# A change to a kernel

A Trainium2 kernel in raw Bass. Each change is traced through the code before it is run; then its result is given, and at the end why.

## The inputs

From the reference program:

~~~python
D_MODEL = 1024
BATCH = 1
SEQ = 256
DEPTH = 2
CHUNK = 64
EPS = 1e-6
F32 = jnp.float32
SC_WIDTH = 512
SC_KERNEL = 3
SSM_D_INNER = 1024
SSM_HEAD_DIM = 64
SSM_HEADS = SSM_D_INNER // SSM_HEAD_DIM
SSM_GROUPS = 4
SSM_STATE = 128
SSM_CONV = 4
SSM_CONV_DIM = SSM_D_INNER + 2 * SSM_GROUPS * SSM_STATE
GM_WIDTH = 512
GM_GROUPS = 4
GM_BLOCK = 128
GM_GROUP_DIM = GM_WIDTH // GM_GROUPS
POOL_WIDTH = 512
POOL_WINDOWS = (2, 4, 8, 16)
POOL_GROUP = POOL_WIDTH // len(POOL_WINDOWS)
N_BRANCH = 4
IN_A = 3 * SC_WIDTH
IN_B = SSM_D_INNER + SSM_CONV_DIM + SSM_HEADS
IN_C = 2 * GM_WIDTH
IN_D = POOL_WIDTH
IN_TOTAL = IN_A + IN_B + IN_C + IN_D
D_FF = 2816
N_EXPERTS = 8
TOP_K = 2
D_FF_EXPERT = 3584
N_DENSE = (DEPTH + 1) // 2
N_MOE = DEPTH // 2
kernel_name = "hybrid_parallel_gated_mixers_moe"
~~~

The reference program's inputs, by name, type and shape:

~~~text
x: float32 [1, 256, 1024]
norm1_g: float32 [2, 1024]
w_in: float32 [2, 1024, 6160]
w_gate: float32 [2, 1024, 4096]
sc_conv_w: float32 [2, 3, 512]
ssm_conv_w: float32 [2, 4, 2048]
ssm_conv_b: float32 [2, 2048]
ssm_dt_bias: float32 [2, 16]
ssm_a_log: float32 [2, 16]
ssm_d: float32 [2, 16]
ssm_norm_g: float32 [2, 1024]
gm_ln_g: float32 [2, 512]
gm_ln_b: float32 [2, 512]
gm_ws: float32 [2, 4, 128, 128]
gm_bias: float32 [2, 4, 128]
pool_map: float32 [2, 4, 128, 128]
pool_scale: float32 [2, 512]
w_br_a: float32 [2, 512, 1024]
w_br_b: float32 [2, 1024, 1024]
w_br_c: float32 [2, 512, 1024]
w_br_d: float32 [2, 512, 1024]
w_out: float32 [2, 1024, 1024]
norm2_g: float32 [2, 1024]
ffn_wg: float32 [1, 1024, 2816]
ffn_wu: float32 [1, 1024, 2816]
ffn_wd: float32 [1, 2816, 1024]
router_w: float32 [1, 1024, 8]
moe_wg: float32 [1, 8, 1024, 3584]
moe_wu: float32 [1, 8, 1024, 3584]
moe_wd: float32 [1, 8, 3584, 1024]
final_g: float32 [1024]
~~~

## The kernel

This version passes the check below. Parts that the changes do not touch are left out, as marked.

~~~python
from contextlib import ExitStack
import numpy as np
import concourse.bass as bass
from concourse import mybir
D = 1024
SEQ = 256
DEPTH = 2
P = 128
KT = D // P
TT = SEQ // P
UNIT = 2048
BLOCKS = UNIT // P
EPS = 1e-6
HEADS, HEAD_DIM, GROUPS = 16, 64, 4
# ... lines 15 to 23 left out
RING = 3
AHEAD = 2
XBC, GU, GV, PD, A_H, A_B, A_C, ZB = 0, 16, 20, 24, 28, 32, 36, 40
N_PROJ = 48
# ... lines 28 to 33 stand in the diff
EARLY_UNITS = 3 * STEPS
B_UNITS = KT * KT // BLOCKS
OUT_UNITS = KT * KT // BLOCKS
U_EARLY = IN_UNITS
U_GB = U_EARLY + EARLY_UNITS
U_PB = U_GB + B_UNITS
U_OUT = U_PB + B_UNITS
MIX_UNITS = U_OUT + OUT_UNITS
# ... lines 42 to 69 left out
def trunk(nc, x_in, par_in, con_in, fin_in, mix_w, ff_w, moe_w, out, rows, made):
    f32, f32r, i32, u32 = mybir.dt.float32, mybir.dt.float32r, mybir.dt.int32, mybir.dt.uint32
    ACT, ALU, AX = mybir.ActivationFunctionType, mybir.AluOpType, mybir.AxisListType
    ds = bass.ds
    ctx = ExitStack()
    with ctx:
        def sb(name, shape, dt=f32):
            return ctx.enter_context(nc.sbuf_tensor(name, shape, dt))
        def sem(name):
            return ctx.enter_context(nc.semaphore(name))
        with nc.sbuf_tensor("weight_raw_r", [P, RING, UNIT], f32r) as raw_r:
            pass
        raw = sb("weight_raw", [P, RING, UNIT])
        hi = sb("weight_hi", [P, RING, UNIT], f32r)
        lo = sb("weight_lo", [P, RING, UNIT], f32r)
# ... lines 85 to 92 stand in the diff
        with nc.sbuf_tensor("pool_tmp", [P, 24, SEQ], f32) as pool_tmp:
# ... lines 94 to 96 left out
        with nc.sbuf_tensor("tmp", [P, 16, SEQ], f32) as tmp:
            pass
        yb_pair = sb("yb_pair", [P, 8, 2, SEQ], f32r)
        yb_hi, yb_lo = yb_pair[:, :, 0, :], yb_pair[:, :, 1, :]
        par = sb("par", [P, N_PAR])
        con = sb("con", [P, N_CON])
# ... lines 103 to 114 stand in the diff
        zeros = sb("zeros", [P, 512])
        ints = sb("ints", [P, 32], i32)
        PS = ctx.enter_context(nc.psum_tensor("psum", [P, 8, 512], f32))
        def bank(b, n=1):
            return PS[:, b:b + n, :].rearrange("p b n -> p (b n)")
        def tiles(ap, n=SEQ):
            return ap.rearrange("p (t n) -> p t n", n=n)
        def flat(ap):
            return ap.rearrange("p t n -> p (t n)")
# ... lines 124 to 126 left out
        def C_(name, i=0, n=None):
            a, b = CON[name]
            return con[:, a + i:(b if n is None else a + i + n)]
# ... lines 130 to 132 left out
        dec0 = tiles(flat(proj[:, 36:40, :]))
        dec1 = tiles(scr[:, 0:512], P)
# ... lines 135 to 140 stand in the diff
        rstd_pair = rstd_row[:].rearrange("p (a n) -> p a n", a=1).broadcast_to([P, 2, SEQ])
# ... lines 142 to 146 left out
        def spread_rows(n):
            return bank(4 + n // 2)[:, (n % 2) * SEQ:(n % 2 + 1) * SEQ]
# ... lines 149 to 153 left out
        pick_g = tiles(flat(proj[:, 44:45, :]), P)
        x_tok, x_gain = (flat(t).rearrange("p (t c) -> p t c", t=TT) for t in (sq, h))
# ... lines 156 to 161 left out
        made_id = ints[:, 12:16]
        pickT = y_hi[:, 11, :]
        ssq, pre = small[:, 7, :, 0:2], small[:, 8, :, 0:1]
        std, rstd = small[:, 9, :, 0:1], small[:, 10, :, 0:1]
        gate_col = small[:, 11, 0, 0:1]
# ... lines 167 to 176 stand in the diff
        route = par[:, 0:1536]
        NT = EXPERTS
# ... lines 179 to 184 left out
        logit, top, comb, chosen, slot = (table(TT, NT) for _ in range(5))
        place_f, g1, g2 = table(TT, NT), table(TT, 1), table(TT, 1)
# ... lines 187 to 192 left out
        made_f = table(4)
# ... lines 194 to 199 left out
        def lo_e(v):
# ... lines 201 to 207 stand in the diff
        def hi_free(v, item):
# ... lines 209 to 215 left out
        first_landed = [sem(f"first_landed{i}") for i in range(2)]
# ... lines 217 to 232 stand in the diff
        MOE_U = MIX_UNITS + FF_UNITS + MIX_UNITS
        def base_of(layer):
            return layer * (MIX_UNITS + FF_UNITS)
        def last_split(layer, u):
# ... lines 237 to 242 stand in the diff
        def _(sp):
            def load(src, first, j, i=0):
# ... lines 245 to 321 left out
        def _(act):
# ... lines 323 to 329 left out
            def used(u):
                act.wait_ge(unit_used, RING + u + 1)
# ... lines 332 to 340 left out
            def norm_std(n):
                act.wait_ge(S["norm_sum"], n + 1)
                A(rstd_row[:], sums_bank(n), ACT.Sqrt, bias=C_("eps"), scale=1.0 / D).then_inc(S["std_done"], 1)
# ... lines 344 to 350 stand in the diff
                A(hi_e(v), raw_e(v), ACT.Copy).then_inc(hi_done, 1)
            def mixer_unit(layer, u, behind_split=None):
# ... lines 353 to 365 left out
                elif u == U_V + 1:
# ... lines 367 to 369 left out
                    act.wait_ge(*win(layer, U_V))
                    A(flat(proj[:, GU:GU + 4, :]), flat(proj[:, GU:GU + 4, :]), ACT.Gelu_apprx_tanh).then_inc(S["gelu_done"], 1)
                elif u < IN_UNITS:
# ... lines 373 to 379 stand in the diff
                    step, part = divmod(u - U_EARLY, 3)
                    if part == 1:
# ... lines 382 to 387 left out
                elif u < U_PB:
                    n, part = divmod(u - U_GB, 2)
                    if part == 1:
# ... lines 391 to 394 left out
                        used(b + u)
                        A(gate_b[:, 1, cols(n)], bank(2 * n + 1), ACT.Sigmoid).then_inc(S["gate_b_done"], 1)
# ... lines 397 to 403 stand in the diff
            def stage(name, layer):
# ... lines 405 to 440 left out
                elif kind == "seg":
                    n_before = 2 * (GROUPS * layer + g)
                    for n in range(4):
                        if n % 2 == 0:
                            act.wait_ge(S["clamped"], n_before + n // 2 + 1)
                        A(dec0[:, n, P:], spread_rows(n)[:, P:], ACT.Exp, bias=run_cols[:, 2, 4 * g + n:4 * g + n + 1])
                    A(flat(dec1), flat(dec1), ACT.Exp)
# ... lines 448 to 457 stand in the diff
                        if half == 0:
                            act.wait_ge(S["early_added"], TT * STEPS * (layer + 1))
                        A(yb_hi[:, 4 * half:4 * half + 4, :], y_b[:, 4 * half:4 * half + 4, :], ACT.Copy).then_inc(S["yb_hi"], 1)
            def half_unit(u, part):
                some = slice(part * HALF, (part + 1) * HALF)
# ... lines 463 to 465 left out
            for layer in range(DEPTH):
# ... lines 467 to 494 left out
                if layer == 0:
# ... lines 496 to 519 left out
                    with act.Fori(0, FF_STEPS - 2) as i:
# ... lines 521 to 531 stand in the diff
                    split_e(v + AHEAD_E, item)
            def body(item, final):
                v = 4
                for c in range(CHUNKS):
# ... lines 536 to 542 left out
                    if ahead:
# ... lines 544 to 546 left out
                        for _ in range(2):
# ... lines 548 to 554 stand in the diff
                act.wait_ge(made_stored, 16 * (item + 1))
                if final:
                    act.wait_ge(S["gate_col"], 1)
# ... lines 558 to 571 left out
            def tokens_kept(half):
                for t in range(TT):
                    A(x_tok[:, t, 512 * half:512 * half + 512], bank(4 + 2 * t + half), ACT.Copy).then_inc(S["x_tok_done"], 1)
# ... lines 575 to 581 left out
# ... lines 582 to 596 stand in the diff
            split_e(6)
# ... lines 598 to 620 left out
        def _(dve):
            V = nc.vector
            dve_n = [0]
            def link(ins):
                dve_n[0] += 1
                ins.then_inc(dve_order, 1)
                dve.wait_ge(dve_order, dve_n[0])
# ... lines 628 to 631 left out
            def rest(out_, whole, hi_part, signal):
                V.tensor_tensor(out_, whole, hi_part.bitcast(f32), ALU.subtract).then_inc(signal, 1)
# ... lines 634 to 639 left out
            def norm_row(n):
                dve.wait_ge(S["std_done"], n + 1)
                V.reciprocal(rstd_row[:], rstd_row[:]).then_inc(S["rstd_row"], 1)
                dve.wait_ge(S["rstd_row"], n + 1)
# ... lines 644 to 650 stand in the diff
# ... lines 651 to 656 left out
            def evacuated(layer, u):
                dve.wait_ge(unit_used, RING + base_of(layer) + u + 1)
                scaled(flat(proj[:, 2 * u:2 * u + 2, :]), u).then_inc(S["first_evac"], 1)
            def split_e(v, item=0):
                dve.wait_ge(hi_done, MOE_U + v + item * ITEM_UNITS + 1)
# ... lines 662 to 668 stand in the diff
# ... lines 669 to 680 left out
                if u == 2:
                    norm_row(2 * layer)
                    normed(layer)
                    for early in range(FIRST - 1):
# ... lines 685 to 690 stand in the diff
# ... lines 691 to 734 left out
                    last = V.tensor_scalar(h[:, k, :], x[:, k, :], C_("moe_gain", k, 1), None, ALU.mult)
# ... lines 736 to 738 left out
            def stage(name, layer):
# ... lines 740 to 806 left out
                    V.tensor_tensor(flat(u_), flat(u_), flat(v_), ALU.mult).then_inc(S["yc_f"], 1)
# ... lines 808 to 836 left out
                elif kind == "score":
# ... lines 838 to 841 left out
                    last.then_inc(S["score_done"], 1)
                elif kind == "rows":
                    dve.wait_ge(S["rows_hi"], layer + 1)
# ... lines 845 to 851 stand in the diff
# ... lines 852 to 861 left out
                elif kind == "y_sq":
                    dve.wait_ge(S["yz_done"], GROUPS * (layer + 1))
                    link(V.tensor_tensor(flat(y_sq), flat(y_b), flat(y_b), ALU.mult))
                    pairs = y_sq.rearrange("p (g t) n -> p g t n", t=2)
# ... lines 866 to 880 stand in the diff
                        four = slice(4 * half, 4 * half + 4)
                        dve.wait_ge(S["yb_hi"], 2 * layer + half + 1)
                        rest(yb_lo[:, four, :], y_b[:, four, :], yb_hi[:, four, :], S["yb_lo"])
            u_, v_, pd = (proj[:, n:n + 4, :] for n in (GU, GV, PD))
            def half_unit(u, part):
                some = slice(part * HALF, (part + 1) * HALF)
# ... lines 887 to 890 left out
            for layer in range(DEPTH):
# ... lines 892 to 900 left out
                if layer == 0:
# ... lines 902 to 909 stand in the diff
# ... lines 910 to 983 left out
# ... lines 984 to 1008 stand in the diff
                gate = (g1, g2)[n][:, t, :]
                V.scalar_tensor_tensor(x_tok[:, t, :], (rows_sb, x_gain)[n][:, t, :], gate, x_tok[:, t, :], ALU.mult, ALU.add)\
# ... lines 1011 to 1017 left out
            def body(item, final):
                v = 4
                for c in range(CHUNKS):
# ... lines 1021 to 1030 left out
                    if ahead:
                        for _ in range(2):
                            split_ahead(v, item, final)
                            v += 1
# ... lines 1035 to 1041 stand in the diff
                            picks(item + 1)
                        else:
                            for t in range(TT):
                                last = V.tensor_scalar(pick_g[:, t, :], C_("iota"), item_slot[:, t, ds(item, 1)],
                                                       item_gate[:, t, ds(item, 1)], ALU.is_equal, ALU.mult)
# ... lines 1047 to 1049 left out
                        V.tensor_copy(row_id, bank(7)[:, SEQ:SEQ + 1]).then_inc(S["id_done"], 1)
# ... lines 1051 to 1053 left out
                        V.tensor_reduce(gate_col, bank(7)[:, 0:SEQ], AX.X, ALU.add).then_inc(S["gate_col"], 1)
                    if c == 1 and final:
                        dve.wait_ge(S["made_f"], 1)
                        V.tensor_copy(made_id, made_f).then_inc(S["made_id"], 1)
# ... lines 1058 to 1063 left out
                    for _ in range(2):
                        split_ahead(v, item, final)
# ... lines 1066 to 1077 stand in the diff
            link(V.tensor_scalar(count[:, 0:1], count[:, 0:1], 1.0, None, ALU.max))
            link(V.tensor_scalar(cum, count, float(P) + 0.5, None, ALU.is_gt))
            link(V.scalar_tensor_tensor(blocks_e, count, 0.5, cum, ALU.is_gt, ALU.add))
            link(V.tensor_tensor_scan(cum, C_("ones", 0, NT), blocks_e, 0.0, ALU.mult, ALU.add))
# ... lines 1082 to 1085 left out
            V.tensor_tensor(one_hot, C_("experts").rearrange("p (a b) -> p a b", a=1).broadcast_to([P, MAX_ITEMS, NT]),
# ... lines 1087 to 1092 stand in the diff
            dve.wait_ge(unit_used, RING + MOE_U + 4)
# ... lines 1094 to 1129 left out
            V.tensor_scalar(x_gain[:, 1, :], x_gain[:, 1, :], rstd[:, 1, :], None, ALU.mult).then_inc(S["rstd_done"], 1)
        @block.gpsimd
        def _(gp):
            G = nc.gpsimd
            gp_n = [0]
            def link(ins):
                gp_n[0] += 1
                ins.then_inc(gp_order, 1)
                gp.wait_ge(gp_order, gp_n[0])
# ... lines 1139 to 1183 left out
                G.tensor_tensor(flat(a_b), flat(a_b), flat(a_c), ALU.mult).then_inc(S["ya_f"], 1)
                if layer == 0:
                    squares_added(2 * layer + 1)
            gp.wait_ge(S["m_lo"], PAIRS * DEPTH)
            G.memset(ys, 0.0).then_inc(S["zeros_done"], 1)
# ... lines 1189 to 1194 stand in the diff
                gp.dma_start(rows[t * P:(t + 1) * P, :], rows_sb[:, t, :]).then_inc(rows_stored, 16)
            gp.wait_ge(S["items_done"], 1)
# ... lines 1197 to 1222 left out
            link(G.tensor_scalar(base_e[:, 0:1], cum[:, NT - 1:NT], float(P), None, ALU.mult))
# ... lines 1224 to 1230 stand in the diff
                gp.sem_inc(S["rows_asked"], 1)
                gp.indirect_dma_start(xs, None, rows, bass.IndirectOffsetOnAxis(ap=row_id.bitcast(u32), axis=0)).then_inc(rows_landed, 16)
            gp.wait_ge(made_stored, 16 * (last_item + 1))
            gp.wait_ge(S["made_id"], 1)
            gp.sem_inc(S["rows_asked"], 1)
# ... lines 1236 to 1240 left out
        def _(pe):
            def mm(o, a, b_, start, stop, **k):
                return nc.tensor.matmul(o, a, b_, start=start, stop=stop, skip_group_check=True, **k)
# ... lines 1244 to 1252 left out
            def tile_pair(b_out, first, j, ready=None, early=KT, a=(h_hi, h_lo), between=None):
# ... lines 1254 to 1256 left out
                for n, (t, ks) in enumerate(parts):
                    for k in ks:
                        if ready and t == 0 and k % 2 == 0:
                            pe.wait_ge(ready[0], ready[1] + k // 2 + 1)
                        last = product(bank(b_out)[:, t * SEQ:(t + 1) * SEQ], (first + j) % RING, KT * t + k,
                                       a[0][:, k, :], a[1][:, k, :], k == 0 and (early == KT or t == 0), k == KT - 1)
# ... lines 1263 to 1281 stand in the diff
                for k in (0, 1, KT - 2, KT - 1):
# ... lines 1283 to 1298 left out
            def early_unit(layer, u):
                step, part = divmod(u - U_EARLY, 3)
# ... lines 1301 to 1307 stand in the diff
                else:
# ... lines 1309 to 1320 left out
                        last = nc.tensor.transpose(bank(4 + k // 2)[:, at:at + P], merged[:, t, k * P:(k + 1) * P], C_("ident"))
# ... lines 1322 to 1332 left out
            def mixer_unit(layer, u):
# ... lines 1334 to 1336 left out
                if u in (U_V, U_V + 1):
# ... lines 1338 to 1343 stand in the diff
                    xg = (yb_hi, yb_lo)
                    if u >= FIRST:
                        tile_pair(u % 4, b, u, (S["h_lo_done"], PAIRS * layer) if u == FIRST else None)
# ... lines 1347 to 1353 left out
                elif u < U_PB:
                    n, part = divmod(u - U_GB, 2)
# ... lines 1356 to 1358 left out
                        pe.wait_ge(S["early_added"], TT * STEPS * (layer + 1))
# ... lines 1360 to 1367 stand in the diff
                else:
# ... lines 1369 to 1395 left out
                        last = nc.tensor.transpose(bank(4 + 2 * t + k // 4)[:, (k % 4) * P:(k % 4 + 1) * P], x[:, k, t * P:(t + 1) * P], C_("ident"))
# ... lines 1397 to 1406 left out
            def stage(name, layer):
# ... lines 1408 to 1467 left out
                elif kind == "seg":
                    pe.wait_ge(S["run_rows"], layer + 1)
# ... lines 1470 to 1476 stand in the diff
                    if layer or g:
                        pe.wait_ge(S["y_done"], GROUPS * layer + g)
# ... lines 1479 to 1484 left out
                    last.then_inc(S["y_ps"], 1)
# ... lines 1486 to 1498 stand in the diff
            for _ in range(8):
# ... lines 1500 to 1552 left out
            mm(bank(0)[:, 64 + EXPERTS:64 + TT * EXPERTS], C_("ones"), chosen[:, 0:EXPERTS], False, True).then_inc(S["pos_ps"], 1)
            mm(bank(1)[:, 64:64 + TT * EXPERTS], C_("ones"), chosen, True, True).then_inc(S["pos_ps"], 1)
# ... lines 1555 to 1563 stand in the diff
                    last = mm(o, xg_lo[:, kk, :], hi_e(v)[:, w], False, kk == KT - 1)
                last.then_inc(unit_used, 1)
# ... lines 1566 to 1576 left out
            def gather(item):
                pe.wait_ge(rows_landed, 16 * item)
                for half in range(2):
                    for k in range(4 * half, 4 * half + 4):
                        last = nc.tensor.transpose(bank(2 + half)[:, (k % 4) * P:(k % 4 + 1) * P], xs[:, k * P:(k + 1) * P], C_("ident"))
                    last.then_inc(S["gather_ps"], 1)
# ... lines 1583 to 1599 stand in the diff
                mm(o, pickT[:, one], ys_hi[:, half], True, False)
                return mm(o, pickT[:, one], ys_lo[:, half], False, True)
            def body(item, final):
                v = 4
                for c in range(CHUNKS):
                    ahead = not (final and c == CHUNKS - 1)
# ... lines 1606 to 1616 stand in the diff
                        up(bank(5), v + 3, 1, item)
# ... lines 1618 to 1626 left out
                            last = nc.tensor.transpose(bank(7)[:, t * P:(t + 1) * P], pick_g[:, t, :], C_("ident"))
# ... lines 1628 to 1638 left out
            def turn_hidden(item, c):
                pe.wait_ge(S["eh_done"], item * CHUNKS + c + 1)
                for f in range(4):
                    last = nc.tensor.transpose(bank(6)[:, f * P:(f + 1) * P], ff_h[:, f * P:(f + 1) * P], C_("ident"))
# ... lines 1643 to 1653 stand in the diff
# ... lines 1654 to 1679 left out
    early = [(gate[:, n], q[name][layer]) for n, name in ((0, "w_br_a"), (2, "w_br_c"), (3, "w_br_d"))]
# ... lines 1681 to 1693 left out
    def up(w):
        return w.reshape(EXPERTS, 2, 4, P, CHUNKS, CHUNK_F).transpose(0, 4, 1, 3, 2, 5).reshape(EXPERTS, CHUNKS, 2, P, UNIT)
# ... lines 1696 to 1708 left out
    parts = [per_channel(q["norm1_g"][layer]), per_channel(q["norm2_g"][layer]), per_channel(q["sc_conv_w"][layer]),
             per_channel(q["ssm_conv_w"][layer]), per_channel(q["ssm_conv_b"][layer]), rows(q["ssm_dt_bias"][layer]),
             rows(q["ssm_a_log"][layer]), per_channel(np.repeat(q["ssm_d"][layer], HEAD_DIM)), per_channel(q["ssm_norm_g"][layer]),
             per_channel(q["gm_ln_g"][layer]), per_channel(q["gm_ln_b"][layer]), per_channel(q["pool_scale"][layer]), w_dt,
             q["gm_ws"][layer].transpose(2, 0, 1).reshape(P, -1), rows(q["gm_bias"][layer]),
             q["pool_map"][layer].transpose(1, 0, 2).reshape(P, -1)]
# ... lines 1715 to 1720 left out
    parts = [f(np.eye(P)), f(r[:, None] <= r[None, :]), f(np.ones((P, P))), f(r[:, None] > r[None, :]), wide(r + 1), wide(inv),
             wide(np.arange(EXPERTS)), wide(np.repeat(np.arange(MAX_ITEMS), EXPERTS)), wide([EPS]), f(np.stack([r, r + P], 1)), per_channel(q["norm2_g"][DEPTH - 1]),
             q["router_w"][0].reshape(KT, P, EXPERTS).transpose(1, 0, 2).reshape(P, -1)]
# ... lines 1724 to 1741 left out
    rows = nc.dram_tensor("token_rows", (SEQ, D), mybir.dt.float32, kind="Internal").ap()
# ... lines 1743 to 1746 left out
~~~

## The check

Each version is built for the chip and then run in the instruction-level simulator with its race detector on. The run must end, and the outputs must be finite and agree with the reference within bounds. A version can fail by a data race, a semaphore race, a deadlock, NaN or inf, wrong values, a read of memory that it has not written, or a refusal by the build. The simulator fills memory that was never written with NaN and refuses most reads of bytes that still belong to an earlier tile.

## Change 1, to the kernel above

~~~diff
--- before.py
+++ after.py
@@ -28,6 +28,7 @@
 IN_UNITS = N_PROJ // 2
 FIRST = 4
 U_V = GV // 2
+PAIRED = 16
 EARLY = ("a", "c", "d")
 HALVES = D // 512
 STEPS = HALVES * len(EARLY)
@@ -85,8 +86,8 @@
         x = sb("x", [P, KT, SEQ])
         with nc.sbuf_tensor("first_raw", [P, 2, UNIT], f32) as first_raw:
             pass
-        h_hi = sb("h_hi", [P, KT, SEQ], f32r)
-        h_lo = sb("h_lo", [P, KT, SEQ], f32r)
+        h_pair = sb("h_pair", [P, KT, 2, SEQ], f32r)
+        h_hi, h_lo = h_pair[:, :, 0, :], h_pair[:, :, 1, :]
         with nc.sbuf_tensor("proj_r", [P, N_PROJ, SEQ], f32r) as proj_r:
             pass
         proj = sb("proj", [P, N_PROJ, SEQ])
@@ -103,12 +104,13 @@
         scr = sb("scr", [P, 1024])
         small = sb("small", [P, 12, 2, HEADS])
         da = sb("da", [P, TT, 3 * HEADS])
-        run_rows = sb("run_rows", [3 * HEADS, SEQ], f32r)
-        of_head = sb("of_head", [3 * HEADS, HEADS], f32r)
+        run_rows = sb("run_rows", [P, SEQ], f32r)
+        of_head = sb("of_head", [P, HEADS], f32r)
         run_cols = sb("run_cols", [P, 3, HEADS])
         ones_r = sb("ones_r", [P, P], f32r)
         of_quarter = sb("of_quarter", [P, HEADS])
         tok_r = sb("tok_r", [P, TT, 2], f32r)
+        top_row = sb("top_row", [P, 1])
         stat = sb("stat", [P, 2 * GROUPS])
         row = sb("row", [P, SEQ])
         rstd_row = sb("rstd_row", [P, SEQ])
@@ -135,6 +137,7 @@
         merged, gate_b = (flat(proj[:, n:n + 8, :]).rearrange("p (t c) -> p t c", t=TT) for n in (16, 24))
         y_b = proj[:, ZB:ZB + 8, :]
         y_sq = proj[:, 8:16, :]
+        y_std = scr[:, 0:SEQ]
         vT, v_dev = (tiles(flat(tmp[:, n:n + 4, :]), 512) for n in (8, 12))
         v_sum, v_less, v_var, v_dev_std = (tiles(stat[:, n:n + TT], 1) for n in (0, 2, 4, 6))
         sums_a, sums_b, pooled = pool_tmp[:, 0:4, :], pool_tmp[:, 12:16, :], pool_tmp[:, 20:24, :]
@@ -167,10 +170,11 @@
         spill = tiles(flat(proj[:, 40:48, :]), 512)
         hid_hi, hid_lo = y_hi[:, 0:2, :], y_lo[:, 0:2, :]
         last_hi, last_lo = y_hi[:, 2:4, :], y_lo[:, 2:4, :]
-        tok_hi, tok_lo = (yb_pair[:, n:n + 4, :, :].rearrange("p (t k) a n -> p t (k a n)", t=TT) for n in (0, 4))
         xg_hi, xg_lo = (tiles(flat(t[:, 0:4, :]), P) for t in (y_hi, y_lo))
         hT_hi, hT_lo = (tiles(flat(t[:, 4:6, :]), P) for t in (y_hi, y_lo))
         end_hi, end_lo = (tiles(flat(t[:, 0:2, :]), P) for t in (y_hi, y_lo))
+        first_parts = [(b, range(2 * n, 2 * n + 2)) for n, b in enumerate((2, 3, 6, 7))]
+        item_parts = [(2 + n, range(4 * n, 4 * n + 4)) for n in range(2)]
         def turned(final, c):
             return (end_hi, end_lo) if final and c == CHUNKS - 1 else (hT_hi, hT_lo)
         pick = tiles(flat(y_hi[:, 6:7, :]), P)
@@ -201,7 +205,7 @@
             n = v % RAW_E
             if n < RING:
                 return flat(proj_r[:, 8 * n:8 * n + 8, :])
-            return raw_r[:, n - RING, :] if n < 2 * RING else flat(h_hi[:])
+            return raw_r[:, n - RING, :] if n < 2 * RING else h_pair[:, 0:4, :, :].rearrange("p k a n -> p (k a n)")
         def hi_e(v):
             n = v % HI_E
             return (hi, lo)[n % 2][:, n // 2, :]
@@ -217,16 +221,16 @@
         dve_order, gp_order = sem("dve_order"), sem("gp_order")
         S = {n: sem(n) for n in (
             "sq_done", "sq_added", "norm_sum", "std_done", "rstd_row", "x_sum", "first_hi", "first_lo", "xg_hi_done", "xg_lo_done", "h_done", "h_hi_done", "h_lo_done", "first_evac", "dt_sum", "dt_row", "dt_raw",
-            "win_done", "gelu_done", "ws_sum", "v_less", "v_dev", "v_std", "v_norm",
+            "win_half", "win_done", "gelu_done", "ws_sum", "v_less", "v_dev", "v_std", "v_norm",
             "ws_masked", "s_done", "pooled", "pool_out", "a_sc", "a_exp", "da_done", "dt_w", "dt_ln", "conv_acc", "conv_done",
-            "z_done", "xs_T", "xdt_done", "cb_ps", "cb_done", "rows_ps", "rows_hi", "run_rows", "seg_done", "clamped", "dec_exp", "score_done", "y_ps",
-            "y_done", "yz_done", "yb_sq_added", "yb_sum", "yb_std", "yb_diag", "yb_rstd", "ya_f", "ya_hi", "ya_lo", "yc_f",
+            "z_done", "xs_T", "xdt_done", "cb_ps", "cb_done", "rows_ps", "rows_blank", "rows_hi", "run_rows", "seg_done", "clamped", "dec_exp", "score_done", "y_ps",
+            "y_done", "yz_done", "yb_sq_added", "yb_sum", "yb_std", "yb_recip", "yb_rstd", "ya_f", "ya_hi", "ya_lo", "yc_f",
             "yc_hi", "yc_lo", "yd_f", "yd_hi", "yd_lo", "yb_f", "yb_hi", "yb_lo", "early_ps", "gate_done", "early_added", "late_ps", "gate_b_done", "merge_done", "mT_ps",
             "m_hi", "m_lo", "half_copied", "g_scaled", "silu_done", "hid_done",
             "ff_bank", "y_bank", "x_added", "xg_done", "xT_ps", "x_tok_done", "ssq_done", "pre_done",
             "tok_std", "rstd_done", "router_ps", "gap_exp", "gap_in", "sel_done",
             "pos_ps", "items_done", "tables_done", "zeros_done",
-            "tok_hi_done", "tok_lo_done", "pick_done", "pick_g_done", "gather_ps", "rows_done", "id_ps", "id_done", "rows_asked", "made_f", "made_id", "pickT_ps", "gate_col",
+            "pick_done", "pick_g_done", "gather_ps", "rows_done", "id_ps", "id_done", "rows_asked", "made_f", "made_id", "pickT_ps", "gate_col",
             "eg_hi_done", "eg_lo_done", "hT_ps", "hT_hi_done", "hT_lo_done", "esilu_done", "eh_done",
             "ys_done", "ys_hi_done", "ys_lo_done", "made_added", "end_ps", "end_added", "end_sq", "end_gain")}
         PAIRS = KT // 2
@@ -237,6 +241,9 @@
             return layer == DEPTH - 1 and u + AHEAD >= MIX_UNITS
         def win(layer, units):
             return (S["first_evac"], FIRST * layer + units) if units <= FIRST else (S["win_done"], (IN_UNITS - FIRST) * layer + units - FIRST)
+        def halves(u, part):
+            b = 2 * (u % 2)
+            return PS[:, b:b + 2, part * SEQ:(part + 1) * SEQ]
         HALF = UNIT // 2
         block = ctx.enter_context(nc.Block())
         @block.sync
@@ -344,7 +351,7 @@
             def norm_high(layer):
                 for q in range(PAIRS):
                     act.wait_ge(S["h_done"], PAIRS * layer + q + 1)
-                    A(flat(h_hi[:, 2 * q:2 * q + 2, :]), flat(h[:, 2 * q:2 * q + 2, :]), ACT.Copy).then_inc(S["h_hi_done"], 1)
+                    A(h_hi[:, 2 * q:2 * q + 2, :], h[:, 2 * q:2 * q + 2, :], ACT.Copy).then_inc(S["h_hi_done"], 1)
             def split_e(v, item=0):
                 act.wait_ge(raw_e_landed[v % RAW_E], 16 * (v // RAW_E + 1 + item * (ITEM_UNITS // RAW_E)))
                 act.wait_ge(unit_used, hi_free(v, item))
@@ -373,7 +380,10 @@
                     if u == 2:
                         norm_std(2 * layer)
                         norm_high(layer)
-                    if u >= FIRST:
+                    if u >= PAIRED:
+                        used(b + u)
+                        A(proj[:, 2 * u:2 * u + 2, :], halves(u, 0), ACT.Copy).then_inc(S["win_half"], 1)
+                    elif u >= FIRST:
                         used(b + u)
                         A(flat(proj[:, 2 * u:2 * u + 2, :]), bank(u % 4), ACT.Copy).then_inc(S["win_done"], 1)
                 elif u < U_GB:
@@ -397,7 +407,7 @@
                 elif U_PB + 2 <= u < U_OUT:
                     for q in (0, 1) if u == U_PB + 2 else (2, 3):
                         act.wait_ge(S["mT_ps"], PAIRS * layer + q + 1)
-                        A(flat(h_hi[:, 2 * q:2 * q + 2, :]), bank(4 + q), ACT.Copy).then_inc(S["m_hi"], 1)
+                        A(h_hi[:, 2 * q:2 * q + 2, :], tiles(bank(4 + q)), ACT.Copy).then_inc(S["m_hi"], 1)
                 elif u > U_OUT and layer == 0:
                     high(1, u - U_OUT - 1)
                     squares(u - U_OUT - 1)
@@ -448,10 +458,11 @@
                     A(dec0[:, :, 0:P], dec0[:, :, 0:P], ACT.Exp).then_inc(S["dec_exp"], 1)
                 elif kind == "rows":
                     act.wait_ge(S["rows_ps"], layer + 1)
-                    A(run_rows[:], bank(4)[0:3 * HEADS, 0:SEQ], ACT.Copy).then_inc(S["rows_hi"], 1)
+                    act.wait_ge(S["rows_blank"], 1)
+                    A(run_rows[0:3 * HEADS, :], bank(4)[0:3 * HEADS, 0:SEQ], ACT.Copy).then_inc(S["rows_hi"], 1)
                 elif kind == "y_sum":
                     act.wait_ge(S["yb_sum"], layer + 1)
-                    A(stat[:], bank(4)[:, 0:2 * GROUPS], ACT.Sqrt, bias=C_("eps"), scale=1.0 / 256).then_inc(S["yb_std"], 1)
+                    A(y_std, bank(4)[:, 0:SEQ], ACT.Sqrt, bias=C_("eps"), scale=1.0 / 256).then_inc(S["yb_std"], 1)
                 elif kind == "y_norm":
                     for half in range(2):
                         act.wait_ge(S["yb_f"], 2 * layer + half + 1)
@@ -521,11 +532,11 @@
                         step(i, False)
                     step(FF_STEPS - 2, True)
                     split(f0, FF_UNITS - 1 + AHEAD)
-            def gathered(first):
-                for half in range(2):
-                    act.wait_ge(S["gather_ps"], first + half + 1)
-                    for k in range(4 * half, 4 * half + 4):
-                        last = A(xg_hi[:, k, :], bank(2 + half)[:, (k % 4) * P:(k % 4 + 1) * P], ACT.Copy, scale=C_("moe_gain", k, 1))
+            def gathered(parts, earlier):
+                for n, (b, ks) in enumerate(parts):
+                    act.wait_ge(S["gather_ps"], earlier + n + 1)
+                    for k in ks:
+                        last = A(xg_hi[:, k, :], bank(b)[:, (k - ks[0]) * P:(k - ks[0] + 1) * P], ACT.Copy, scale=C_("moe_gain", k, 1))
                     last.then_inc(S["eg_hi_done"], 1)
             def split_ahead(v, item, final):
                 if not final or v + AHEAD_E < ITEM_UNITS:
@@ -548,7 +559,7 @@
                             split_ahead(v, item, final)
                             v += 1
                         if c == CHUNKS - 2 and not final:
-                            gathered(2 * item + 2)
+                            gathered(item_parts, PAIRS + 2 * item)
                     for _ in range(2):
                         split_ahead(v, item, final)
                         v += 1
@@ -582,15 +593,9 @@
             for t in range(TT):
                 act.wait_ge(S["ssq_done"], TT + t + 1)
                 A(std[:, t, :], ssq[:, t, 1:2], ACT.Sqrt, bias=pre[:, t, :], scale=1.0 / D).then_inc(S["tok_std"], 1)
-            act.wait_ge(S["rstd_done"], 1)
-            for half in range(2):
-                for t in range(TT):
-                    A(tok_hi[:, t, 512 * half:512 * half + 512], bank(4 + 2 * t + half), ACT.Copy, scale=rstd[:, t, :])\
-                        .then_inc(S["tok_hi_done"], 1)
+            tokens_kept(1)
             split_e(4)
-            gathered(0)
-            act.wait_ge(S["tok_lo_done"], 2 * TT)
-            tokens_kept(1)
+            gathered(first_parts, 0)
             act.wait_ge(S["gap_in"], 1)
             A(small[:, 6, :, 0:1], small[:, 5, :, 0:1], ACT.Exp).then_inc(S["gap_exp"], 1)
             split_e(5)
@@ -644,7 +649,7 @@
             def normed(layer):
                 def lows(q):
                     dve.wait_ge(S["h_hi_done"], PAIRS * layer + q + 1)
-                    rest(flat(h_lo[:, 2 * q:2 * q + 2, :]), flat(h[:, 2 * q:2 * q + 2, :]), flat(h_hi[:, 2 * q:2 * q + 2, :]), S["h_lo_done"])
+                    rest(h_lo[:, 2 * q:2 * q + 2, :], h[:, 2 * q:2 * q + 2, :], h_hi[:, 2 * q:2 * q + 2, :], S["h_lo_done"])
                 for q in range(PAIRS):
                     for k in (2 * q, 2 * q + 1):
                         last = V.scalar_tensor_tensor(h[:, k, :], x[:, k, :], P_("norm1", k, 1), rstd_row[:], ALU.mult, ALU.mult)
@@ -662,7 +667,7 @@
                 V.tensor_tensor(lo_e(v), raw_e(v), hi_e(v).bitcast(f32), ALU.subtract).then_inc(lo_done, 1)
             def merged_low(layer, q):
                 dve.wait_ge(S["m_hi"], PAIRS * layer + q + 1)
-                rest(flat(h_lo[:, 2 * q:2 * q + 2, :]), bank(4 + q), flat(h_hi[:, 2 * q:2 * q + 2, :]), S["m_lo"])
+                rest(h_lo[:, 2 * q:2 * q + 2, :], tiles(bank(4 + q)), h_hi[:, 2 * q:2 * q + 2, :], S["m_lo"])
             def mixer_unit(layer, u):
                 b = base_of(layer)
                 if layer == 0 and u > U_OUT:
@@ -685,6 +690,9 @@
                         evacuated(layer, early)
                 elif u == FIRST - 1:
                     evacuated(layer, u)
+                elif PAIRED <= u < IN_UNITS:
+                    dve.wait_ge(S["win_half"], (IN_UNITS - PAIRED) * layer + u - PAIRED + 1)
+                    V.tensor_tensor(proj[:, 2 * u:2 * u + 2, :], proj[:, 2 * u:2 * u + 2, :], halves(u, 1), ALU.add).then_inc(S["win_done"], 1)
                 elif U_EARLY <= u < U_GB:
                     step, part = divmod(u - U_EARLY, 3)
                     if part == 2:
@@ -845,7 +853,7 @@
                     sums = bank(4)[:, SEQ:SEQ + 3 * HEADS].rearrange("p (t n) -> p t n", t=3)
                     V.tensor_scalar(run_cols[:, 0:2, :], sums[:, 0:2, :], -1.0, None, ALU.mult)
                     V.tensor_copy(run_cols[:, 2, :], sums[:, 2, :])
-                    V.tensor_tensor(run_rows[2 * HEADS:, :], bank(4)[2 * HEADS:3 * HEADS, 0:SEQ], run_rows[2 * HEADS:, :].bitcast(f32), ALU.subtract)\
+                    V.tensor_tensor(run_rows[2 * HEADS:3 * HEADS, :], bank(4)[2 * HEADS:3 * HEADS, 0:SEQ], run_rows[2 * HEADS:3 * HEADS, :].bitcast(f32), ALU.subtract)\
                         .then_inc(S["run_rows"], 1)
                 elif kind == "y":
                     dve.wait_ge(S["y_ps"], GROUPS * layer + g + 1)
@@ -866,15 +874,12 @@
                     V.tensor_tensor(pairs[:, :, 0, :], pairs[:, :, 0, :], pairs[:, :, 1, :], ALU.add).then_inc(S["yb_sq_added"], 1)
                 elif kind == "y_sum":
                     dve.wait_ge(S["yb_std"], layer + 1)
-                    link(V.reciprocal(stat[:], stat[:]))
-                    n = 2 * GROUPS
-                    V.tensor_tensor(tiles(scr[:], P), C_("ident").rearrange("p (a n) -> p a n", a=1).broadcast_to([P, n, P]),
-                                    tiles(stat[:], 1).broadcast_to([P, n, P]), ALU.mult).then_inc(S["yb_diag"], 1)
+                    V.reciprocal(y_std, y_std).then_inc(S["yb_recip"], 1)
                 elif kind == "y_norm":
                     dve.wait_ge(S["yb_rstd"], layer + 1)
                     for c in range(8):
                         last = V.scalar_tensor_tensor(y_b[:, c, :], y_b[:, c, :], P_("norm_g", c, 1),
-                                                      bank(4, 2)[:, (c // 2) * SEQ:(c // 2 + 1) * SEQ], ALU.mult, ALU.mult)
+                                                      bank(4 + c // 2)[:, 0:SEQ], ALU.mult, ALU.mult)
                         if c % 4 == 3:
                             last.then_inc(S["yb_f"], 1)
                     for half in range(2):
@@ -902,8 +907,11 @@
                     V.memset(da[:, :, HEADS:2 * HEADS], 0.0)
                     V.tensor_copy(ones_r[:], C_("ones"))
                     V.tensor_copy(tok_r[:], tiles(C_("tok_id"), 1).broadcast_to([P, TT, 2]))
+                    V.tensor_reduce(top_row[:], C_("ident").rearrange("p (g n) -> p n g", g=GROUPS)[:, 0, :], AX.X, ALU.add)
                     V.tensor_reduce(of_quarter[:], C_("ident").rearrange("p (g n) -> p n g", g=4)[:, 0:HEADS, :], AX.X, ALU.add)
-                    V.tensor_tensor(of_head[:], C_("ident")[0:3 * HEADS, 0:HEADS], C_("ident")[0:3 * HEADS, 2 * HEADS:3 * HEADS], ALU.add)
+                    V.tensor_tensor(of_head[:], C_("ident", 0, HEADS), C_("ident", 2 * HEADS, HEADS), ALU.add)
+                    dve.wait_ge(gp_order, 1)
+                    V.tensor_copy(run_rows[:], zeros[:, 0:SEQ]).then_inc(S["rows_blank"], 1)
                 u = 0
                 for name, n in PLAN:
                     stage(name, layer)
@@ -984,25 +992,19 @@
             dve.wait_ge(S["pos_ps"], 1)
             ranks, counts = (bank(n)[:, 64:64 + TT * NT].rearrange("p (t n) -> p t n", t=TT) for n in (0, 1))
             link(V.tensor_tensor(slot, ranks, chosen, ALU.mult))
+            dve.wait_ge(S["rstd_done"], 1)
             for t in range(TT):
-                last = V.tensor_scalar(pick[:, t, :], C_("iota"), slot[:, t, 0:1], None, ALU.is_equal)
+                last = V.tensor_scalar(pick_g[:, t, :], C_("iota"), slot[:, t, 0:1], rstd[:, t, :], ALU.is_equal, ALU.mult)
             last.then_inc(S["pick_done"], 1)
-            dve.wait_ge(S["rstd_done"], 1)
-            for half in range(2):
-                for t in range(TT):
-                    dve.wait_ge(S["tok_hi_done"], TT * half + t + 1)
-                    some = slice(512 * half, 512 * half + 512)
-                    V.scalar_tensor_tensor(tok_lo[:, t, some], bank(4 + 2 * t + half), rstd[:, t, :], tok_hi[:, t, some].bitcast(f32),
-                                           ALU.mult, ALU.subtract).then_inc(S["tok_lo_done"], 1)
             def picks(item):
                 for t in range(TT):
                     last = V.tensor_scalar(pick[:, t, :], C_("iota"), item_slot[:, t, ds(item, 1)], None, ALU.is_equal)
                 last.then_inc(S["pick_done"], 1)
-            def gathered(first):
-                for half in range(2):
-                    dve.wait_ge(S["eg_hi_done"], first + half + 1)
-                    for k in range(4 * half, 4 * half + 4):
-                        last = V.scalar_tensor_tensor(xg_lo[:, k, :], bank(2 + half)[:, (k % 4) * P:(k % 4 + 1) * P], C_("moe_gain", k, 1),
+            def gathered(parts, earlier):
+                for n, (b, ks) in enumerate(parts):
+                    dve.wait_ge(S["eg_hi_done"], earlier + n + 1)
+                    for k in ks:
+                        last = V.scalar_tensor_tensor(xg_lo[:, k, :], bank(b)[:, (k - ks[0]) * P:(k - ks[0] + 1) * P], C_("moe_gain", k, 1),
                                                       xg_hi[:, k, :].bitcast(f32), ALU.mult, ALU.subtract)
                     last.then_inc(S["eg_lo_done"], 1)
             def add_made(t, n):
@@ -1035,7 +1037,7 @@
                         dve.wait_ge(unit_used, RING + MOE_U + v + item * ITEM_UNITS)
                         gated(item, c + 1)
                         if c == CHUNKS - 2 and not final:
-                            gathered(2 * item + 2)
+                            gathered(item_parts, PAIRS + 2 * item)
                     if c == 2:
                         dve.wait_ge(S["tables_done"], 1)
                         if not final:
@@ -1066,12 +1068,6 @@
                         v += 1
             link(V.tensor_tensor(small[:, 5, :, 0:1], top[:, :, 1:2], top[:, :, 0:1], ALU.subtract))
             V.tensor_tensor(small[:, 5, :, 0:1], small[:, 5, :, 0:1], rstd, ALU.mult).then_inc(S["gap_in"], 1)
-            gathered(0)
-            split_e(3)
-            dve.wait_ge(S["gap_exp"], 1)
-            link(V.tensor_scalar(g2, small[:, 6, :, 0:1], 1.0, None, ALU.add))
-            link(V.reciprocal(g1, g2))
-            link(V.tensor_tensor(g2, g1, small[:, 6, :, 0:1], ALU.mult))
             dve.wait_ge(S["pos_ps"], 2)
             link(V.tensor_copy(count, counts[:, 0, :]))
             link(V.tensor_tensor(count, count, counts[:, 1, :], ALU.add))
@@ -1087,6 +1083,12 @@
                             tiles(expert_f, 1).broadcast_to([P, MAX_ITEMS, NT]), ALU.is_equal)
             link(V.memset(second, 0.0))
             link(V.tensor_tensor(second[:, 1:], expert_f[:, 1:], expert_f[:, :MAX_ITEMS - 1], ALU.is_equal))
+            gathered(first_parts, 0)
+            split_e(3)
+            dve.wait_ge(S["gap_exp"], 1)
+            link(V.tensor_scalar(g2, small[:, 6, :, 0:1], 1.0, None, ALU.add))
+            link(V.reciprocal(g1, g2))
+            link(V.tensor_tensor(g2, g1, small[:, 6, :, 0:1], ALU.mult))
             V.tensor_scalar(ints[:, 31:32], cum[:, NT - 1:NT], -1.0, None, ALU.add).then_inc(S["items_done"], 1)
             for v in (4, 5, 6):
                 split_e(v)
@@ -1189,6 +1191,7 @@
             gp.wait_ge(S["xT_ps"], 2 * TT)
             gp.wait_ge(S["x_tok_done"], 2 * TT)
             gp.wait_ge(S["rstd_done"], 1)
+            gp.wait_ge(S["eg_lo_done"], PAIRS)
             for t in range(TT):
                 G.tensor_scalar(rows_sb[:, t, :], x_tok[:, t, :], rstd[:, t, :], None, ALU.mult).then_inc(S["rows_done"], 1)
                 gp.wait_ge(S["rows_done"], t + 1)
@@ -1224,7 +1227,6 @@
             link(G.tensor_scalar(stays, made_f, base_e[:, 0:1], None, ALU.is_lt))
             G.tensor_tensor(made_f, made_f, stays, ALU.mult).then_inc(S["made_f"], 1)
             gp.wait_ge(rows_stored, 16 * TT)
-            gp.wait_ge(S["tok_lo_done"], 2 * TT)
             last_item = gp.value_load(ints[0:1, 31:32], min_val=MIN_ITEMS - 1, max_val=MAX_ITEMS - 1)
             with gp.Fori(0, last_item) as item:
                 gp.wait_ge(S["id_done"], item + 1)
@@ -1263,19 +1265,22 @@
                     if n == 0 and between:
                         between()
                 last.then_inc(unit_used, 1)
-            def up_pair(b_out, j, ready=None, early=KT):
+            def paired(b_out, slot, pair, ready=None, early=KT):
                 parts = [(t, range(0, early)) for t in range(2)]
                 if early < KT:
                     parts += [(t, range(early, KT)) for t in range(2)]
-                slot = (MIX_UNITS + j) % RING
                 for t, ks in parts:
                     for k in ks:
                         if ready and t == 0 and k % 2 == 0:
                             pe.wait_ge(ready[0], ready[1] + k // 2 + 1)
                         w = slice((KT * t + k) * P, (KT * t + k + 1) * P)
-                        mm(tiles(bank(b_out + t)), hi[:, slot, w], yb_pair[:, k, :, :], k == 0, False)
-                        last = mm(bank(b_out + t)[:, 0:SEQ], lo[:, slot, w], yb_hi[:, k, :], False, k == KT - 1)
+                        mm(tiles(bank(b_out + t)), hi[:, slot, w], pair[:, k, :, :], k == 0, False)
+                    for k in ks:
+                        w = slice((KT * t + k) * P, (KT * t + k + 1) * P)
+                        last = mm(bank(b_out + t)[:, 0:SEQ], lo[:, slot, w], pair[:, k, 0, :], False, k == KT - 1)
                 last.then_inc(unit_used, 1)
+            def up_pair(b_out, j, ready=None, early=KT):
+                paired(b_out, (MIX_UNITS + j) % RING, yb_pair, ready, early)
             def split_is(u):
                 pe.wait_ge(lo_done, RING + u + 1)
             def norm_sums(n):
@@ -1301,7 +1306,7 @@
                 slot = (base_of(layer) + u) % RING
                 if part < 2:
                     if step == 0:
-                        pe.wait_ge(*win(layer, IN_UNITS - 2))
+                        pe.wait_ge(*win(layer, IN_UNITS - 1))
                     elif part == 0:
                         pe.wait_ge(S["gate_done"], TT * (STEPS * layer + step))
                     wide_unit(slot, 0, h_hi, h_lo, 4 * part, part == 0, part == 1, "early_ps" if part else None)
@@ -1338,6 +1343,9 @@
                     if u == U_V:
                         pe.wait_ge(*win(layer, U_V - 2))
                     wide_unit((b + u) % RING, 2, h_hi, h_lo, 4 * (u - U_V), u == U_V, u > U_V)
+                elif PAIRED <= u < IN_UNITS:
+                    pe.wait_ge(*win(layer, u - 2 if u == PAIRED else u - 1))
+                    paired(2 * (u % 2), (b + u) % RING, h_pair)
                 elif u < IN_UNITS:
                     if u >= FIRST:
                         pe.wait_ge(*win(layer, u - 3))
@@ -1360,8 +1368,8 @@
                     wide_unit((b + u) % RING, 2 * n, h_hi, h_lo, 4 * part, part == 0, part == 1, "late_ps" if part else None)
                 elif u < U_OUT:
                     n, part = divmod(u - U_PB, 2)
-                    if u == U_PB:
-                        pe.wait_ge(S["yb_lo"], 2 * (layer + 1))
+                    if n == 0:
+                        pe.wait_ge(S["yb_lo"], 2 * layer + part + 1)
                     if u == U_OUT - 1:
                         merged_turned(layer, 0)
                     wide_unit((b + u) % RING, 4 + 2 * n, yb_hi, yb_lo, 4 * part, part == 0, part == 1, "late_ps" if part else None)
@@ -1470,7 +1478,7 @@
                     pe.wait_ge(S["yd_f"], layer + 1)
                     pe.wait_ge(S["cb_done"], GROUPS * (layer + 1))
                     for n in range(4):
-                        last = mm(spread_rows(n), of_head[:, 4 * g + n:4 * g + n + 1].broadcast_to([3 * HEADS, P]), run_rows[:], True, True)
+                        last = mm(spread_rows(n), of_head[:, 4 * g + n:4 * g + n + 1].broadcast_to([P, P]), run_rows[:], True, True)
                     last.then_inc(S["seg_done"], 1)
                 elif kind == "y":
                     pe.wait_ge(S["score_done"], GROUPS * layer + g + 1)
@@ -1486,13 +1494,13 @@
                 elif kind == "y_sum":
                     pe.wait_ge(S["yb_sq_added"], layer + 1)
                     for n in range(GROUPS):
-                        for t in range(TT):
-                            last = mm(bank(4)[:, TT * n + t:TT * n + t + 1], y_sq[:, 2 * n, t * P:(t + 1) * P], C_("ones", 0, 1), True, True)
+                        last = mm(bank(4)[32 * n:32 * n + 32, 0:SEQ], C_("ones", 0, 32), y_sq[:, 2 * n, :], True, True)
                     last.then_inc(S["yb_sum"], 1)
                 elif kind == "y_spread":
-                    pe.wait_ge(S["yb_diag"], layer + 1)
-                    for n in range(2):
-                        last = mm(bank(4 + n), C_("ones"), scr[:, 512 * n:512 * n + 512], True, True)
+                    pe.wait_ge(S["yb_recip"], layer + 1)
+                    for n in range(GROUPS):
+                        rows = slice(32 * n, 32 * n + 32)
+                        last = mm(bank(4 + n)[:, 0:SEQ], top_row[rows, :].broadcast_to([32, P]), y_std[rows, :], True, True)
                     last.then_inc(S["yb_rstd"], 1)
             pe.sem_inc(unit_used, RING)
             pe.wait_ge(gp_order, 1)
@@ -1555,9 +1563,11 @@
             idle(2, 5)
             def split_e_is(v, item):
                 pe.wait_ge(lo_done, RING + MOE_U + v + item * ITEM_UNITS + 1)
-            def up(o, v, half, item=0):
+            def up(o, v, half, item=0, first=False):
                 split_e_is(v, item)
                 for k in range(4):
+                    if first and k % 2 == 0:
+                        pe.wait_ge(S["eg_lo_done"], 2 * half + k // 2 + 1)
                     w, kk = slice(k * CHUNK_F, (k + 1) * CHUNK_F), 4 * half + k
                     mm(o, xg_hi[:, kk, :], hi_e(v)[:, w], kk == 0, False)
                     mm(o, xg_hi[:, kk, :], lo_e(v)[:, w], False, False)
@@ -1583,17 +1593,13 @@
             def first_gather():
                 pe.wait_ge(S["pick_done"], 1)
                 pe.wait_ge(S["x_added"], PAIRS)
-                for half in range(2):
-                    pe.wait_ge(S["tok_hi_done"], TT * (half + 1))
-                    for k in range(4 * half, 4 * half + 4):
+                for n, (b, ks) in enumerate(first_parts):
+                    if n % 2 == 0:
+                        pe.wait_ge(S["x_tok_done"], TT * (n // 2 + 1))
+                    for k in ks:
                         for t in range(TT):
-                            mm(bank(2 + half)[:, (k % 4) * P:(k % 4 + 1) * P], tok_hi[:, t, k * P:(k + 1) * P], pick[:, t, :],
-                               k % 4 == 0 and t == 0, False)
-                    for t in range(TT):
-                        pe.wait_ge(S["tok_lo_done"], TT * half + t + 1)
-                        for k in range(4 * half, 4 * half + 4):
-                            last = mm(bank(2 + half)[:, (k % 4) * P:(k % 4 + 1) * P], tok_lo[:, t, k * P:(k + 1) * P], pick[:, t, :],
-                                      False, t == 1)
+                            last = mm(bank(b)[:, (k - ks[0]) * P:(k - ks[0] + 1) * P], x_tok[:, t, k * P:(k + 1) * P], pick_g[:, t, :],
+                                      t == 0, t == 1)
                     last.then_inc(S["gather_ps"], 1)
             def spread(o, t, n):
                 one, half = slice(t * P, (t + 1) * P), slice(512 * n, 512 * n + 512)
@@ -1606,11 +1612,11 @@
                     if ahead:
                         pe.wait_ge(S["esilu_done"], item * CHUNKS + c + 1)
                         if c == CHUNKS - 1:
-                            pe.wait_ge(S["eg_lo_done"], 2 * item + 3)
+                            pe.wait_ge(S["eg_lo_done"], PAIRS + 2 * item + 1)
                         up(bank(4), v, 0, item)
                     if ahead:
                         if c == CHUNKS - 1:
-                            pe.wait_ge(S["eg_lo_done"], 2 * item + 4)
+                            pe.wait_ge(S["eg_lo_done"], PAIRS + 2 * item + 2)
                         up(bank(4), v + 1, 1, item)
                         turn_hidden(item, c)
                         up(bank(5), v + 2, 0, item)
@@ -1643,11 +1649,7 @@
                 last.then_inc(S["hT_ps"], 1)
             first_gather()
             for v in range(4):
-                if v < 2:
-                    pe.wait_ge(S["eg_lo_done"], v + 1)
-                if v == 2:
-                    pe.wait_ge(S["x_tok_done"], 2 * TT)
-                up(bank(4 + v // 2), v, v % 2)
+                up(bank(4 + v // 2), v, v % 2, first=v < 2)
             pe.wait_ge(S["items_done"], 1)
             last_item = pe.value_load(ints[0:1, 31:32], min_val=MIN_ITEMS - 1, max_val=MAX_ITEMS - 1)
             with pe.Fori(0, last_item) as item:
~~~

### Trace

1. Hunks in order.
- `PAIRED = 16`.
- `h_hi`, `h_lo` become strided views of `h_pair` [P,8,2,256].
- `run_rows`, `of_head` grow to 128 partitions; `top_row` is new.
- `y_std = scr[:, 0:SEQ]`.
- `tok_hi`, `tok_lo` go; `first_parts` (banks 2,3,6,7, two k each) and `item_parts` (banks 2,3) arrive.
- The last expert slot becomes `h_pair[:, 0:4]`.
- Semaphores: `win_half`, `rows_blank`, `yb_recip` added; `yb_diag`, `tok_hi_done`, `tok_lo_done` removed.
- `halves(u, part)`: banks 2(u%2) and the next.
- ACT: `flat` dropped on `h_hi`; units 16 to 23 copy half 0; "rows" waits on `rows_blank`; "y_sum" writes `y_std`; `gathered` takes parts; `tokens_kept(1)` moves up.
- DVE: `flat` dropped; adds half 1; slice 32:48; reciprocal of `y_std`; "y_norm" reads banks 4 to 7; `top_row`, `of_head`, blanking of `run_rows`; `pick_g` scaled by `rstd`; `gathered` and the g1/g2 block move down.
- GpSimd: waits `eg_lo_done` >= 4, loses the `tok_lo_done` wait.
- PE: `paired`; early wait 22 to 23; paired units; split `yb_lo` wait; "seg" with K=128; new "y_sum" and "y_spread"; `up(first)`; `first_gather`; shifted counts.

2. Space. `h_pair` is 8×2×256×4 = 16 KiB per partition, equal to the two tensors it replaces. The extra partitions of `run_rows` and `of_head` were already reserved. `top_row` itself is 4 bytes per partition. `h_pair[:, 0:4]` is 4×2×256 = 2048 = UNIT, and it is contiguous.

3. Paired units, banks. u=15 uses bank 3 by `u % 4`; u=16 uses 0,1; u=17 uses 2,3; u=23 uses 2,3. `win(layer, n)` means units below n are evacuated.
- u=16 waits `win(14)`. Banks 0,1 were last used by units 12 and 13, so this covers them.
- u=17 waits `win(16)`, covering 14 and 15.
- u=18 waits `win(17)`, covering 16.
- u=23 waits `win(22)`, covering 21.
- The first early unit writes from bank 0 and waits `win(23)`, covering unit 22.

`win_done` now has two incrementers: ACT for units 4 to 15, DVE for 16 to 23. Can they interleave? DVE's increment for 16 follows `win_half`, which ACT raises after its copy of 15. In layer 1, ACT's first increment (u=4) comes after all of layer 0. The total stays 20 per layer. The `win_half` targets are 8·layer + 1 to 8, one per ACT copy.

4. Paired arithmetic. Bank t gets hi·[h_hi|h_lo] over 512 columns, started at k=0; lo·h_hi then adds into columns 0:256. With `early < KT`, the later parts continue without start on bits that are still set, since each t owns its bank. ACT copies columns 0:256 and DVE adds 256:512 with one PSUM input, after `win_half`, so the two engines do not meet in a bank. The sum hi·hi + lo·hi + hi·lo is kept.

5. `run_rows`. DVE writes zeros over all 128 rows after `gp_order >= 1`, the wait the PE also uses. The memset of `zeros` itself is left out. ACT overwrites rows 0:48 only after `rows_blank`. `of_head` is ident[:,0:16] + ident[:,32:48], zero on rows 48 to 127, against zero rows of `run_rows`. The product is unchanged and finite.

6. "y_sum". Group n writes partitions 32n:32n+32 of bank 4, with M=32, each a complete start/stop group. The Trainium skill, TensorE: Matmul & The Clock Gate, lets the output's start partition 0/32/64/96 select the column tile. All 128 partitions × 256 columns are written before `yb_sum`, so the Sqrt into `y_std` reads nothing stale. `scr[:, 0:256]` lies inside the range the old diagonal wrote one step later. The new write is on ACT, after its own Exp on `dec1` and after `yb_sum`, which follows `yz_done` of all groups and so the score stages. Other users of `scr` are left out.

7. "y_spread". `top_row` sums ident columns 0,32,64,96 (g=4, n=32, index 0), giving 1 on the first row of each quadrant. Row tile n (K=32, both operands starting at 32n) spreads row 32n of the reciprocal over bank 4+n. The Trainium skill, PSUM — Partial Sum Buffer, forbids different row tiles in one bank at once; here each has its own bank. "y_norm" reads `bank(4 + c // 2)`, and c//2 is the group. Are banks 6 and 7, new here, free? The late gates write `2 * n` and `2n+1` (0 to 3). `U_PB` writes banks 4 to 7 only after `yb_lo`. Which banks the early units past part 1 use, and the order in `PLAN`, are left out. "y_norm" writes `yb_hi` only after `early_added` is complete, which suggests the early units overlap these stages, but no printed line puts them in banks 6 or 7.

8. `yb_lo` wait at U_PB. Part 0 reads k 0:4 and waits for 2·layer+1; part 1 waits for 2·layer+2. Part 0 writes banks 4 and 5 while DVE might read PSUM? All eight `scalar_tensor_tensor` reads precede the first `rest` on the same engine, and `rest` waits on `yb_hi`. The reads of banks 4,5 (c 0 to 3) completed at `yb_f`; banks 6,7 are written at n=1, after both `yb_lo`.

9. `first_gather`. Banks 6,7 hold the token transposes of t=1 (`4 + 2t + half`). Parts n=0,1 wait `x_tok_done >= 2` and read columns 0:512. Parts n=2,3 wait `>= 4`, so ACT has copied banks 5 and 7, and earlier 4 and 6, before the PE overwrites 6 and 7. ACT raises those counts before `gathered`, so no cycle forms. The dropped wait `x_tok_done >= 4` before `up` on bank 5 is now met inside `first_gather`. Within one bank, k's group (t=0 start, t=1 stop) completes before the next start clears the bits, and clearing leaves data intact. Both operands are f32. Other readers of banks 4 to 7, such as the `ssq` sums, feed `rstd_done`, which now precedes `pick_done`.

10. Counts. The first gather raises `gather_ps`, `eg_hi_done` and `eg_lo_done` four times each. Item 0 waits for 5 and 6, matching `PAIRS + 2*item + 1, 2`. `up(first)` waits 1,2 for half 0 and 3,4 for half 1, each covering two k. `pick_done` is still raised once.

11. `pick_g` is `proj[:, 44]`, inside `spill` (40:48), and is now written before routing ends. The `first_gather` wait on `x_added` stands on the PE side, after the write. The users of `spill` are left out. `rstd_done` follows the norm of the finished x, which places the write after the mixer's out-projection. The expert slots in `proj_r` cover 0:24 only.

12. GpSimd. The new wait `eg_lo_done >= 4` holds back `rows_sb`. DVE's `gathered` depends on ACT and PE, and it precedes `items_done`, which GpSimd waits on later. The removed `tok_lo_done` wait protected `xs` and the old token pair; `eg_lo_done >= 4` implies all of `first_gather` has finished. The `pos_ps >= 2` wait moves earlier on DVE; that matmul precedes `first_gather` on the PE. The moved g1/g2 block stays ahead of `items_done`.

13. Removed waits on ACT: `rstd_done` and `tok_lo_done`. `tokens_kept(1)` reads banks 5,7 earlier, after `ssq_done` reaches 4; its `xT_ps` wait lies in lines left out.

14. Weighing. No printed line yields a certain fault. Counts, banks and values agree on every path traced. The riskiest new accesses are the writes to banks 6,7: in `first_gather`, closed by `pe.wait_ge(S["x_tok_done"], TT * (n // 2 + 1))`, and in "y_spread", whose neighbours are unseen. A race there or on the early `pick_g` write is the next possibility, then a refusal of the quadrant matmuls. The forecast is a pass.

Verdict before the run: it passes the check (chance of passing: 57 in 100).

### Result

The version passed the check. It also gave the right result on a Trainium2 chip.

## Why change 1 passed

A near version failed with a data race:

~~~text
PsumBankConflict: PSUM bank conflict (core 0): DVE READ(psum) and the earlier Activation READ(psum) both use PSUM bank 2, partitions 0-31, and nothing orders them: the earlier instruction is Activation instruction #438 and engine DVE is only synchronized with Activation instructions through #436.
Prior Instruction I-1718 : ACT Activation out=[dt.float32r@y_hi_set+384:[[3072, 128], [1, 128]]] in=[dt.float32@psum_set+1408:[[4096, 128], [1, 128]], 0, dt.float32@con_set+806:[[875, 128], [1, 1]], 0] func=ActivationFunctionType.Copy  update:S[eg_hi_done]++1
[cut]
~~~

From that version to this one (the hunks that bear on the fault; 3 others are left out):

~~~diff
--- before.py
+++ after.py
@@ -174,4 +174,6 @@
         hT_hi, hT_lo = (tiles(flat(t[:, 4:6, :]), P) for t in (y_hi, y_lo))
         end_hi, end_lo = (tiles(flat(t[:, 0:2, :]), P) for t in (y_hi, y_lo))
+        first_parts = [(b, range(2 * n, 2 * n + 2)) for n, b in enumerate((2, 3, 6, 7))]
+        item_parts = [(2 + n, range(4 * n, 4 * n + 4)) for n in range(2)]
         def turned(final, c):
             return (end_hi, end_lo) if final and c == CHUNKS - 1 else (hT_hi, hT_lo)
@@ -531,11 +533,10 @@
                     step(FF_STEPS - 2, True)
                     split(f0, FF_UNITS - 1 + AHEAD)
-            def gathered(first):
-                for k in range(KT):
-                    if k % 4 == 0:
-                        act.wait_ge(S["gather_ps"], first + k // 4 + 1)
-                    last = A(xg_hi[:, k, :], bank(2 + k // 4)[:, (k % 4) * P:(k % 4 + 1) * P], ACT.Copy, scale=C_("moe_gain", k, 1))
-                    if k % 2:
-                        last.then_inc(S["eg_hi_done"], 1)
+            def gathered(parts, earlier):
+                for n, (b, ks) in enumerate(parts):
+                    act.wait_ge(S["gather_ps"], earlier + n + 1)
+                    for k in ks:
+                        last = A(xg_hi[:, k, :], bank(b)[:, (k - ks[0]) * P:(k - ks[0] + 1) * P], ACT.Copy, scale=C_("moe_gain", k, 1))
+                    last.then_inc(S["eg_hi_done"], 1)
             def split_ahead(v, item, final):
                 if not final or v + AHEAD_E < ITEM_UNITS:
@@ -595,5 +596,5 @@
             tokens_kept(1)
             split_e(4)
-            gathered(0)
+            gathered(first_parts, 0)
             act.wait_ge(S["gap_in"], 1)
             A(small[:, 6, :, 0:1], small[:, 5, :, 0:1], ACT.Exp).then_inc(S["gap_exp"], 1)
@@ -1000,12 +1001,11 @@
                     last = V.tensor_scalar(pick[:, t, :], C_("iota"), item_slot[:, t, ds(item, 1)], None, ALU.is_equal)
                 last.then_inc(S["pick_done"], 1)
-            def gathered(first):
-                for k in range(KT):
-                    if k % 2 == 0:
-                        dve.wait_ge(S["eg_hi_done"], PAIRS * first + k // 2 + 1)
-                    last = V.scalar_tensor_tensor(xg_lo[:, k, :], bank(2 + k // 4)[:, (k % 4) * P:(k % 4 + 1) * P], C_("moe_gain", k, 1),
-                                                  xg_hi[:, k, :].bitcast(f32), ALU.mult, ALU.subtract)
-                    if k % 2:
-                        last.then_inc(S["eg_lo_done"], 1)
+            def gathered(parts, earlier):
+                for n, (b, ks) in enumerate(parts):
+                    dve.wait_ge(S["eg_hi_done"], earlier + n + 1)
+                    for k in ks:
+                        last = V.scalar_tensor_tensor(xg_lo[:, k, :], bank(b)[:, (k - ks[0]) * P:(k - ks[0] + 1) * P], C_("moe_gain", k, 1),
+                                                      xg_hi[:, k, :].bitcast(f32), ALU.mult, ALU.subtract)
+                    last.then_inc(S["eg_lo_done"], 1)
             def add_made(t, n):
                 gate = (g1, g2)[n][:, t, :]
@@ -1084,5 +1084,5 @@
             link(V.memset(second, 0.0))
             link(V.tensor_tensor(second[:, 1:], expert_f[:, 1:], expert_f[:, :MAX_ITEMS - 1], ALU.is_equal))
-            gathered(0)
+            gathered(first_parts, 0)
             split_e(3)
             dve.wait_ge(S["gap_exp"], 1)
@@ -1594,9 +1594,10 @@
                 pe.wait_ge(S["pick_done"], 1)
                 pe.wait_ge(S["x_added"], PAIRS)
-                for half in range(2):
-                    pe.wait_ge(S["x_tok_done"], TT * (half + 1))
-                    for k in range(4 * half, 4 * half + 4):
+                for n, (b, ks) in enumerate(first_parts):
+                    if n % 2 == 0:
+                        pe.wait_ge(S["x_tok_done"], TT * (n // 2 + 1))
+                    for k in ks:
                         for t in range(TT):
-                            last = mm(bank(2 + half)[:, (k % 4) * P:(k % 4 + 1) * P], x_tok[:, t, k * P:(k + 1) * P], pick_g[:, t, :],
+                            last = mm(bank(b)[:, (k - ks[0]) * P:(k - ks[0] + 1) * P], x_tok[:, t, k * P:(k + 1) * P], pick_g[:, t, :],
                                       t == 0, t == 1)
                     last.then_inc(S["gather_ps"], 1)
~~~

It holds because in the first gather each `eg_hi_done` increment now releases a whole PSUM bank. The Trainium skill, PSUM — Partial Sum Buffer, states that two engines may not use one bank × quadrant at once, reads against reads included, even on disjoint columns.

In the near version ACT's `gathered` read `bank(2 + k // 4)`, four k per bank, but raised `eg_hi_done` under `if k % 2:`, after two k. DVE's wait at k=0 could therefore be met after ACT's k=1, and nothing kept DVE from reading bank 2 while ACT still copied k=2 and 3 from it. The message fits. I-1718 reads `psum_set+1408` = 2×512 + 3×128 and writes `y_hi_set+384`, so it is k=3 (#438). DVE was synchronized only through #436, two instructions earlier, which is k=1. The DVE instruction is cut off; it is likely the `xg_lo` read at k=0.

Here `first_parts` places two k in each of banks 2, 3, 6, 7, and `last.then_inc(S["eg_hi_done"], 1)` follows the last k of a part. `dve.wait_ge(S["eg_hi_done"], earlier + n + 1)` thus admits DVE to bank b only after ACT has left it. `item_parts` keeps four k and one increment per bank, as the original kernel did. The PE writes banks 6 and 7 only after `x_tok_done` reaches 4.

The trace in hindsight. Steps 9 and 10 carried the forecast: the `x_tok_done >= 4` wait before banks 6 and 7, and the counts 4, then 5 and 6. Neither asked whether ACT and DVE read one bank together inside `gathered`, the very place where the near version failed; step 4 made that check only for the paired units. Steps 5, 6, 7, 11 and 13 rested on left-out lines, and the `ssq` remark in step 9 on a guess. The pass settles, for the checker, the "y_spread" writes to banks 6 and 7, the early `pick_g` write and the build's acceptance of the quadrant matmuls.

To carry over. When a change makes the semaphore between two engines that both read one PSUM result finer, check that each increment covers all of the first engine's reads of that bank. Disjoint columns do not separate two readers of a bank × quadrant.
